# A change to a kernel

A Trainium2 kernel in Tile for eight cores. Each change is traced through the code before it is run; then its result is given, and at the end why.

## The inputs

From the reference program:

~~~python
D_MODEL = 1024
BATCH = 1
SEQ = 512
DEPTH = 2
GRID_W = 64
CTX_LEN = 256
HEAD_DIM = 64
A_HEADS = 8
A_KV_HEADS = 2
C_HEADS = 8
C_KV_HEADS = 2
WINDOW = 128
BLOCK = 128
BRANCH_WIDTH = A_HEADS * HEAD_DIM
B_WIDTH = BRANCH_WIDTH
CONV_W = 3
N_BRANCH = 3
N_MOD = 6
ROPE_THETA = 10000.0
PEER_HEADS = 8
N_KEYS = 128
N_EXPERTS = N_KEYS * N_KEYS
PEER_TOPK = 16
PEER_QDIM = 256
PEER_BLOCK = 128
IN_COLS = (A_HEADS + 2 * A_KV_HEADS + C_HEADS + 2 * C_KV_HEADS) * HEAD_DIM + 3 * B_WIDTH + N_BRANCH * D_MODEL
DEEPNORM_ALPHA = (2 * DEPTH) ** 0.25
DEEPNORM_BETA = (8 * DEPTH) ** -0.25
LN_EPS = 1e-6
RMS_EPS = 1e-6
NEG_INF = -1e30
ATTN_SCALE = HEAD_DIM ** -0.5
kernel_name = 'hybrid_dit_gqa_conv_swa_peer'
_drawn_inputs = setup_float32
def setup_float32(seed: int = 0) -> dict:
    key = jax.random.key(0)
    ks = jax.random.split(key, 21)
    L = DEPTH
    D = D_MODEL
    def nrm(k, shape, scale):
        return jax.random.normal(k, shape, jnp.float32) * scale
    return {
        'x': nrm(ks[0], (BATCH, SEQ, D), 1.0),
        'c': nrm(ks[1], (BATCH, D), 1.0),
        'ctx': nrm(ks[2], (BATCH, CTX_LEN, D), 1.0),
        'c_ctx': nrm(ks[3], (D,), 1.0),
        'w_mod': nrm(ks[4], (L, D, N_MOD * D), 0.5 * D ** -0.5),
        'b_mod': nrm(ks[5], (L, N_MOD * D), 0.02),
        'w_in': nrm(ks[6], (L, D, IN_COLS), D ** -0.5),
        'q_norm': 1.0 + nrm(ks[7], (L, HEAD_DIM), 0.02),
        'k_norm': 1.0 + nrm(ks[8], (L, HEAD_DIM), 0.02),
        'conv_w': nrm(ks[9], (L, CONV_W, B_WIDTH), CONV_W ** -0.5),
        'sink': nrm(ks[10], (L, C_HEADS), 0.5),
        'w_branch': nrm(ks[11], (L, N_BRANCH, BRANCH_WIDTH, D), DEEPNORM_BETA * BRANCH_WIDTH ** -0.5),
        'w_out': nrm(ks[12], (L, D, D), DEEPNORM_BETA * D ** -0.5),
        'ln1_g': 1.0 + nrm(ks[13], (L, D), 0.02),
        'ln1_b': nrm(ks[14], (L, D), 0.02),
        'w_pq': nrm(ks[15], (L, D, PEER_HEADS * PEER_QDIM), D ** -0.5),
        'sub_keys': nrm(ks[16], (L, PEER_HEADS, 2, N_KEYS, PEER_QDIM // 2), (PEER_QDIM // 2) ** -0.5),
        'u_tab': nrm(ks[17], (L, N_EXPERTS, D), D ** -0.5),
        'v_tab': nrm(ks[18], (L, N_EXPERTS, D), DEEPNORM_BETA * PEER_HEADS ** -0.5),
        'ln2_g': 1.0 + nrm(ks[19], (L, D), 0.02),
        'ln2_b': nrm(ks[20], (L, D), 0.02),
    }
def setup_float32(seed=0):
    import zlib
    import numpy as np
    out = dict(_drawn_inputs(seed))
    spreads = {}
    factors = {'ctx': 8.0, 'c_ctx': 7.128, 'b_mod': 7.952, 'q_norm': 8.0, 'k_norm': 8.0, 'sink': 64.0}
    for name, (base, spread) in spreads.items():
        noise = np.random.default_rng([zlib.crc32(name.encode()), seed]).standard_normal(out[name].shape)
        drawn = base * np.exp(spread * noise) if base else spread * noise
        out[name] = __import__('jax').numpy.asarray(drawn.astype(out[name].dtype))
    for name, factor in factors.items():
        out[name] = (out[name] * factor).astype(out[name].dtype)
    return out
def setup_inputs():
    return {k: jnp.asarray(v).astype(jnp.bfloat16) for k, v in setup_float32(0).items()}
~~~

## The kernel

This version passes the check below. Parts that the changes do not touch are left out, as marked.

~~~python
import numpy as np
import ml_dtypes
import concourse.bass as bass
from concourse import mybir
from concourse.kernels.custom_comms.mesh import tile_mesh_einops_device
dt = mybir.dt
A = mybir.AluOpType
F = mybir.ActivationFunctionType
X_AX = mybir.AxisListType.X
CORES = ("core_a", "core_b", "hbm")
GROUPS = [list(range(8))]
ALPHA = 4 ** 0.25
BF, HF, FP, I32 = dt.bfloat16, dt.float16, dt.float32, dt.int32
def input_shard_spec():
    return {
        "conv_w": (None, None, CORES),
        "sink": (None, CORES),
        "w_branch": (None, None, None, CORES),
        "w_pq": (None, None, CORES),
        "sub_keys": (None, CORES, None, None, None),
        "u_tab": (None, CORES, None),
        "v_tab": (None, CORES, None),
    }
def _tables():
# ... lines 25 to 30 left out
    for i in range(128):
        if (i % 32) < 16:
            rot[i + 16, i] = -1.0
        else:
            rot[i - 16, i] = 1.0
    k = np.arange(128)[None, :]
# ... lines 37 to 50 left out
    i7 = np.broadcast_to(np.tile(np.arange(128, dtype=np.int32), 2), (128, 256)).copy()
    return h16, b16, bias, i7
def kernel(tc, ins, outs):
    nc = tc.nc
    V, S, PE, SP = nc.vector, nc.scalar, nc.tensor, nc.sync
    pid = SP.partition_id()
    kvh = pid // 4
    def exch(out, in_, **kw):
        tile_mesh_einops_device(
            tc, out, in_, replica_groups=GROUPS, stream="a2a" if "rearrange" in kw else None, **kw
        )
    h16c, b16c, biasc, i7c = _tables()
# ... lines 63 to 65 left out
    with (
        tc.tile_pool(name="st", bufs=1) as st,
        tc.tile_pool(name="w2", bufs=2) as w2,
        tc.tile_pool(name="ps", bufs=2, space=bass.MemoryType.PSUM) as pp,
        tc.manual_schedule(engines={mybir.EngineType.PE}),
    ):
        def bS(shape, dtype=FP):
            return pp.tile(shape, dtype, name="S", tag="S")
        def bb(shape, dtype=FP):
            return pp.tile(shape, dtype, name="b", tag="b")
        def bh(shape, dtype=FP):
            return pp.tile(shape, dtype, name="h", tag="h")
        todo = []
        def fill(us):
            while us > 0 and todo:
                c, fn = todo.pop(0)
                fn()
                us -= c
        NROW = 102
        rows = st.tile([64, 128], BF, name="rows")
        nrow = st.tile([10, 128], BF, name="nrow")
        crow = st.tile([28, 128], BF, name="crow")
        oneb = st.tile([1, 128], BF, name="oneb")
        cb = st.tile([128, 640], BF, name="cb")
        iot = st.tile([128, 1024], BF, name="iot")
        win = st.tile([128, 8, 960], BF, name="win")
        wbr = st.tile([128, 2, 8, 128], BF, name="wbr")
        wpq = st.tile([128, 8, 256], BF, name="wpq")
        skr = st.tile([128, 2, 128], BF, name="skr")
        skT = st.tile([128, 2, 128], BF, name="skT")
        ch = st.tile([128, 1152], HF, name="ch")
        i7 = st.tile([128, 256], I32, name="i7")
        i7f = i7[:].bitcast(FP)
        sink = st.tile([128, 2], BF, name="sink")
        uTs = []
        def new_uT():
            uTs.append(st.tile([128, 8, 2048], BF, name="uT", tag="uT"))
        new_uT()
        Xg = [st.tile([128, 8, 384], HF, name=f"Xg{h}") for h in range(2)]
        xa = [st.tile([128, 8, 48], FP, name=f"xa{h}") for h in range(2)]
        hsend = [st.tile([128, 8, 48], HF, name=f"hsend{h}") for h in range(2)]
        cols = st.tile([128, NROW], FP, name="cols")
        modA = [st.tile([128, 8, 4], FP, name=f"modA{L}") for L in range(2)]
        modB = [st.tile([128, 8, 8], FP, name=f"modB{L}") for L in range(2)]
        coef = st.tile([128, 2, 2, 4, 16], FP, name="coef")
        csil = st.tile([128, 2, 8], HF, name="csil")
        alcol = st.tile([128, 64], FP, name="alcol")
        warm = st.tile([128, 1], FP, name="warm")
# ... lines 114 to 116 left out
        mlow = cb[:, 384:512]
        mup = cb[:, 512:640]
        iotR = iot[:].rearrange("p (i t) -> p i t", t=8)
        cosT = ch[:, 0:512]
        sinT = ch[:, 512:1024]
        rotm = ch[:, 1024:1152]
        one1 = st.tile([128, 64], HF, name="one1")
        def vtile(shape):
            return w2.tile(shape, BF, name="vt", tag="vt")
        def load_wmod(L, vs, held=None):
            t = vtile([128, 8, 128 * len(vs)])
            for i, v in enumerate(vs):
                if held is not None:
                    held(t[0:1, 0, 128 * i : 128 * i + 1])
            for i, v in enumerate(vs):
                SP.dma_start(
                    out=t[:, :, 128 * i : 128 * i + 128],
                    in_=ins["w_mod"][L, :, bass.ds(pid * 128 + 1024 * v, 128)].rearrange("(k p) c -> p k c", p=128),
                )
            return t
        def load_win(L, part):
            w = ins["w_in"]
            def go(c0, n, src):
                SP.dma_start(
                    out=win[:, :, c0 : c0 + n], in_=w[L, :, bass.ds(src, n)].rearrange("(k p) c -> p k c", p=128)
                )
            if part in (0, 5):
                go(128, 64, kvh * 64 + 512)
            if part in (0, 6):
                go(192, 64, kvh * 64 + 1280)
            if part in (0, 5, 6):
                pass
            elif part == 4:
                go(256, 64, kvh * 64 + 640)
                go(320, 64, kvh * 64 + 1408)
            elif part == 1:
                go(0, 64, pid * 64)
                go(64, 64, pid * 64 + 768)
            elif part == 2:
                go(384, 64, pid * 64 + 2560)
                go(448, 64, pid * 64 + 1536)
                go(512, 64, pid * 64 + 2048)
            else:
                for i in range(3):
                    go(576 + 128 * i, 128, pid * 128 + (3072 + 1024 * i))
        def hold(dst):
            nc.gpsimd.tensor_copy(dst, Xg[1][0:1, 0, 0 : dst.shape[-1]])
        def load_wbr(L):
            wb = ins["w_branch"]
            if L == 0:
                for b0 in (0, 64):
                    for q in range(2):
                        hold(wbr[b0 : b0 + 1, q, 0, 0:1])
            SP.dma_start(out=wbr[0:64, 0, :, :], in_=wb[L, 0].rearrange("(r p) c -> p r c", p=64))
            SP.dma_start(out=wbr[64:128, 0, :, :], in_=wb[L, 2].rearrange("(r p) c -> p r c", p=64))
            for b0 in (0, 64):
                SP.dma_start(out=wbr[b0 : b0 + 64, 1, :, :], in_=wb[L, 1].rearrange("(r p) c -> p r c", p=64))
        def load_pq(L):
            if L == 0:
                hold(wpq[0:1, 0, 0:1])
                hold(skr[0:1, 0, 0:1])
                hold(iot[0:1, 0:1])
                SP.dma_start(out=iot[:], in_=d_b16[:, 640:1664])
                hold(i7f[0:1, 0:1])
                SP.dma_start(out=i7[:], in_=d_i7[:, :])
            SP.dma_start(out=wpq[:], in_=ins["w_pq"][L].rearrange("(k p) c -> p k c", p=128))
            SP.dma_start(out=skr[:], in_=ins["sub_keys"][L, 0].rearrange("s n d -> n s d"))
        def load_wout(L):
            t = st.tile([128, 8, 1024], BF, name="wout", tag="big")
            for q in range(4):
                hold(t[0:1, 2 * q, 0:1])
            for q in range(4):
                SP.dma_start(
                    out=t[:, 2 * q : 2 * q + 2, :],
                    in_=ins["w_out"][L, 256 * q : 256 * q + 256, :].rearrange("(k p) c -> p k c", p=128),
                )
            return t
        uld = {}
        def u_load(L, i, n, t):
            for j in range(0, n, 2):
                if L == 0 and i < 8:
                    hold(t[0:1, j, 0:1])
                SP.dma_start(
                    out=t[:, j : j + 2, :],
                    in_=ins["u_tab"][L, (i + j) * 128 : (i + j) * 128 + 256, :].rearrange("(a p) d -> p a d", p=128),
                )
            for j in range(n):
                uld[L, i + j] = t[:, j, :]
        def u_unit(L, i):
            def f():
                if (L, i) not in uld:
                    u_load(L, i, 4, vtile([128, 4, 1024]))
                ur = uld[L, i]
                tp = bh([128, 8, 128], BF)
                for k in range(8):
                    PE.transpose(tp[:, k, :], ur[:, k * 128 : k * 128 + 128], ident)
                dst = uTs[L][:, :, i * 128 : i * 128 + 128]
                if i % 2 == 0:
                    V.tensor_copy(dst, tp[:])
                else:
                    S.copy(dst, tp[:])
            return (0.55, f)
        def sk_unit():
            def f():
                kp = bh([128, 2, 128], BF)
                for s in range(2):
                    PE.transpose(kp[:, s, :], skr[:, s, :], ident)
                V.tensor_copy(skT[:], kp[:])
            return (0.2, f)
        def mod_mm(L, wm, v0, nv, dst):
            mp = bh([128, nv, 2])
            for j in range(nv):
                for k in range(8):
                    PE.matmul(
                        mp[:, j, :], wm[:, k, j * 128 : j * 128 + 128], csil[:, :, k], start=(k == 0), stop=(k == 7)
                    )
            ms = st.tile([128, nv, 2], FP, name=f"ms{v0}{L}")
            o = 16 + 6 * L + v0
            V.tensor_tensor(ms[:], mp[:], cols[:, o : o + nv].unsqueeze(2).broadcast_to([128, nv, 2]), A.add)
            exch(dst[:], ms[:].rearrange("p j s -> p (j s)"), repeat="R p f -> S p R f")
            return ms
        def mvec(L, v):
            t, v = (modA[L], v) if v < 2 else (modB[L], v - 2)
            return t[:, :, 2 * v : 2 * v + 2].rearrange("p k s -> p s k")
        def lncol(L, w):
            o = 28 + 16 * w + 8 * L
            return cols[:, o : o + 8].unsqueeze(1).broadcast_to([128, 2, 8])
        def coefs(dst_a, dst_b, L, vsc, vsh, Lg, wg):
            da = dst_a.rearrange("p (s k) -> p s k", s=2)
            db = dst_b.rearrange("p (s k) -> p s k", s=2)
            V.tensor_scalar(da, mvec(L, vsc), 1.0, None, A.add)
            if Lg is None:
                V.tensor_copy(db, mvec(L, vsh))
            else:
                V.tensor_tensor(db, da, lncol(Lg, wg + 1), A.mult)
                V.tensor_tensor(db, db, mvec(L, vsh), A.add)
                V.tensor_tensor(da, da, lncol(Lg, wg), A.mult)
        SEG = ((0, 32), (32, 48))
        def cbc(c, seg, n):
            return c[:, seg * 8 : seg * 8 + 8].unsqueeze(2).broadcast_to([128, 8, n])
        def affine(out, inp, sc, bi, nh):
            tmp = w2.tile([128, 8, 48], FP, name="tmpf")
            for seg, (a, b) in enumerate(SEG):
                if b <= nh:
                    V.tensor_tensor(tmp[:, :, a:b], inp[:, :, a:b], cbc(sc, seg, b - a), A.mult)
                    V.tensor_tensor(out[:, :, a:b], tmp[:, :, a:b], cbc(bi, seg, b - a), A.add)
        def send_x(h, nh):
            src = hsend[h][:] if nh == 48 else hs32[h]
            exch(
                Xg[h][:, :, 0 : 8 * nh], src.rearrange("p k t -> p (k t)"), repeat="R p f -> S p R f",
            )
        hs32 = [
            t[:].rearrange("p k t -> p (k t)")[:, 0:256].rearrange("p (k t) -> p k t", t=32) for t in hsend
        ]
        def rsqrt(out, v, nm):
            n = v.shape[-1]
            y = w2.tile([128, n], FP, name=f"rq_y{nm}")
            t = w2.tile([128, n], FP, name=f"rq_t{nm}")
            V.tensor_scalar(y[:].bitcast(I32), v.bitcast(I32), -0.5, 1597463007.0, A.mult, A.add)
            for it in range(2):
                V.tensor_tensor(t[:], y[:], y[:], A.mult)
                V.scalar_tensor_tensor(t[:], t[:], -0.5, v, A.mult, A.mult)
                V.scalar_tensor_tensor(out if it == 1 else y[:], t[:], 1.5, y[:], A.add, A.mult)
        class LayerNorm:
            def __init__(self, h, y, gv, nh):
                self.h, self.nh = h, nh
                with tc.high_priority():
                    self.start(h, y, gv, nh)
            def start(self, h, y, gv, nh):
                self.r16 = w2.tile([128, 8, 48], HF, name="r16")
                self.sq = w2.tile([128, 8, 48], BF, name="sqt")
                tmp = w2.tile([128, 8, 48], FP, name="tmpf")
                for seg, (a, b) in enumerate(SEG):
                    if b <= nh:
                        V.tensor_tensor(tmp[:, :, a:b], y[:, :, a:b], cbc(gv, seg, b - a), A.mult)
                V.tensor_tensor(self.r16[:, :, :nh], tmp[:, :, :nh], xa[h][:, :, :nh], A.add)
                S.activation(self.sq[:, :, :nh], self.r16[:, :, :nh], F.Square)
            def stats(self):
                nh = self.nh
                sp = bb([128, 2, nh])
                for k in range(8):
                    PE.matmul(sp[:, 0, :], ones, self.r16[:, k, :nh], start=(k == 0), stop=(k == 7))
                for k in range(8):
                    PE.matmul(sp[:, 1, :], ones, self.sq[:, k, :nh], start=(k == 0), stop=(k == 7))
                with tc.high_priority():
                    self.moments(sp)
            def moments(self, sp):
                nh = self.nh
                self.m = w2.tile([128, 48], HF, name="st_m")
                v = w2.tile([128, 48], FP, name="st_v")
                q = w2.tile([128, 48], FP, name="st_q")
                self.r = w2.tile([128, 48], HF, name="st_r")
                V.tensor_copy(q[:, :nh], sp[:, 0, :])
                V.tensor_tensor(v[:, :nh], q[:, :nh], q[:, :nh], A.mult)
                V.scalar_tensor_tensor(v[:, :nh], sp[:, 1, :], 1e-6, v[:, :nh], A.add, A.subtract)
                V.tensor_copy(self.m[:, :nh], q[:, :nh])
                V.tensor_scalar(v[:, :nh], v[:, :nh], 1e-6, None, A.max)
                rsqrt(self.r[:, :nh], v[:, :nh], "ln")
            def finish(self, sc, bi, out, Lg, wg, residual):
# ... lines 316 to 318 left out
                if residual:
                    o = 8 * Lg + 16 * wg
                    with tc.high_priority(offset=-200):
                        tmp = w2.tile([128, 8, 48], FP, name="tmpf")
# ... lines 323 to 330 left out
            def normal(self, sc, bi, out):
                h, nh = self.h, self.nh
                mb = self.m[:, :nh].unsqueeze(1).broadcast_to([128, 8, nh])
                rb = self.r[:, :nh].unsqueeze(1).broadcast_to([128, 8, nh])
                n16 = w2.tile([128, 8, 48], HF, name="n16")
                V.tensor_tensor(n16[:, :, :nh], self.r16[:, :, :nh], mb, A.subtract)
                V.tensor_tensor(n16[:, :, :nh], n16[:, :, :nh], rb, A.mult)
                affine(out, n16, sc, bi, nh)
                return n16
# ... lines 340 to 343 left out
        S.dma_start(out=crow[8:16, :], in_=ins["c_ctx"][:].rearrange("(k p) -> k p", p=128))
        S.dma_start(out=cb[:, 0:128], in_=d_b16[:, 0:128])
# ... lines 346 to 350 left out
        xin = w2.tile([96, 1024], BF, name="xin", tag="P")
# ... lines 352 to 364 left out
        ce = st.tile([128, 16], FP, name="ce")
# ... lines 366 to 369 left out
        def behind(src, *dsts):
            for d in dsts:
                nc.gpsimd.tensor_copy(d, src)
        behind(ms0[0:1, 0, 0:1], *[win[0:1, 0, c : c + 1] for c in (192, 256, 320)])
        load_win(0, 6)
# ... lines 375 to 386 left out
        S.dma_start(out=sink[:], in_=ins["sink"][:, :].rearrange("l o -> o l").broadcast_to([128, 2]))
# ... lines 388 to 405 left out
        def mod1():
            a, b = load_wmod(1, (0, 1), hold), load_wmod(1, (2, 3, 4, 5), hold)
            def f():
                mod_mm(1, a, 0, 2, modA[1])
                mod_mm(1, b, 2, 4, modB[1])
            todo.insert(8, (2, f))
        def layer(L):
            last = L == 1
            nh = 32 if last else 48
            W = 8 * nh
            ng = nh // 16
# ... lines 417 to 419 left out
            K16 = st.tile([128, 768], HF, name="K16")
            Q16 = st.tile([128, 768], HF, name="Q16")
            Vt = st.tile([128, 6, 128], BF, name="Vt")
            ybs = st.tile([128, 384], BF, name="ybs")
            gate = [st.tile([128, 3, 384], HF, name=f"gate{h}") for h in range(2)]
            zt = st.tile([64, 772], HF, name="zt")
            ct = st.tile([64, 770], HF, name="ct", tag="q16")
            gbs = st.tile([64, 2, 384], HF, name="gbs")
            def proj(p, c0, n, h, w):
                for k in range(8):
                    PE.matmul(
                        p[0:n, 0 : 8 * w].rearrange("p (r t) -> p r t", t=w), win[:, k, c0 : c0 + n],
                        Xg[h][:, :, k * 48 : k * 48 + w], start=(k == 0), stop=(k == 7),
                    )
            class QK:
                def __init__(self, c0, h, dst, gcol, w):
                    self.h, self.dst, self.w = h, dst, w
                    p = bS([128, 384])
                    proj(p, c0, 128, h, w)
                    pv = p[:, : 8 * w].rearrange("p (r t) -> p r t", t=w)
                    self.sq = w2.tile([64, 384], BF, name="sq", tag="sq")
                    self.qn = w2.tile([128, 256], HF, name="qn")
# ... lines 442 to 447 left out
                    if w > 32:
# ... lines 449 to 452 left out
                        V.tensor_scalar(
                            self.dst[:, o : o + 128].rearrange("p (r t) -> p r t", t=16), pv[:, :, 32:48], gcol, None,
                            A.mult,
                        )
                def rope(self):
                    rp = bb([128, 256])
                    PE.matmul(rp[:], rotm, self.qn[:], start=True, stop=True)
                    sl = slice(256 * self.h, 256 * self.h + 256)
                    t2 = w2.tile([128, 256], HF, name="t2")
                    V.tensor_tensor(t2[:], rp[:], sinT[:, sl], A.mult)
                    V.tensor_tensor(self.qn[:], self.qn[:], cosT[:, sl], A.mult)
                    V.tensor_tensor(self.dst[:, sl], self.qn[:], t2[:], A.add)
                def norm(self):
                    n = self.w // 16
                    ss = bb([128, 4])
                    for j in range(n):
                        PE.matmul(
                            ss[:, j : j + 1], self.sq[:, 128 * j : 128 * j + 128], blk[0:64, 0:1], start=True, stop=True
                        )
                    v = w2.tile([128, 4], FP, name="rv")
                    V.tensor_scalar(v[:, :n], ss[:, :n], 1e-6, None, A.add)
                    self.rs = w2.tile([128, 4], FP, name="rs", bufs=4)
                    rsqrt(self.rs[:, :n], v[:, :n], "k")
                    self.nrs = w2.tile([128, 4], FP, name="nrs", bufs=4)
                    V.tensor_scalar(self.nrs[:, :n], self.rs[:, :n], -1.0, None, A.mult)
                    return self.rs
                def scale(self):
                    rb = bb([128, 384])
                    for j in range(3):
                        dg = w2.tile([128, 128], HF, name="dg")
                        V.tensor_scalar(dg[:], ident, self.rs[:, j : j + 1], None, A.mult)
                        PE.matmul(rb[0:64, 128 * j : 128 * j + 128], one1[:, 0:64], dg[:], start=True, stop=True)
                    for o, a, n in ((256 * self.h, 0, 256), (512 + 128 * self.h, 256, 128)):
                        V.tensor_tensor(
                            self.dst[0:64, o : o + n], self.dst[0:64, o : o + n], rb[0:64, a : a + n], A.mult
                        )
            kg = cols[:, 94 + L : 95 + L]
            qg = cols[:, 92 + L : 93 + L]
            VT = [None, None]
            def vproj(h):
                p = bh([128, 384])
                proj(p, 256, 128, h, 48)
                VT[h] = w2.tile([128, 384], BF, name="VT", tag="sqt")
                pv = p[:].rearrange("p (r t) -> p r t", t=48)
                S.copy(VT[h][:, 0:256].rearrange("p (r t) -> p r t", t=32), pv[:, :, 0:32])
                S.copy(VT[h][:, 256:384].rearrange("p (r t) -> p r t", t=16), pv[:, :, 32:48])
            def vtrans(h):
                vps = bb([128, 3, 128], BF)
                for j in range(3):
                    PE.transpose(vps[:, j, :], VT[h][:, j * 128 : j * 128 + 128], ident)
                V.tensor_copy(Vt[:, 2 * h : 2 * h + 2, :], vps[:, 0:2, :])
                V.tensor_copy(Vt[:, 4 + h, :], vps[:, 2, :])
            def conv_unit(h):
                def f():
                    p = bh([128, 384])
                    proj(p, 384, 128, h, nh)
                    xbs = w2.tile([64, 384], HF, name="xbs", tag="r16")
                    S.copy(xbs[:, :W], p[64:128, :W])
                    pv = p[0:64, :W].rearrange("p (r t) -> p r t", t=nh)
                    xv = xbs[:, :W].rearrange("p (r t) -> p r t", t=nh)
                    V.tensor_tensor(
                        zt[:, 1 + 256 * h : 257 + 256 * h].rearrange("p (r t) -> p r t", t=32), pv[:, :, 0:32],
                        xv[:, :, 0:32], A.mult,
                    )
                    if not last:
                        V.tensor_tensor(
                            zt[:, 515 + 128 * h : 643 + 128 * h].rearrange("p (r t) -> p r t", t=16), pv[:, :, 32:48],
                            xv[:, :, 32:48], A.mult,
                        )
                return (W / 240, f)
            def gb_unit(h):
                def f():
                    p = bh([128, 384])
                    proj(p, 512, 64, h, nh)
                    S.copy(gbs[:, h, :W], p[0:64, :W])
                return (W / 240, f)
            def conv_finish():
                cw = [cols[0:64, 96 + 3 * L + i : 97 + 3 * L + i] for i in range(3)]
                n = 512 if last else 770
                for j in (0, 513, 514, 771):
                    V.memset(zt[:, j : j + 1], 0.0)
                V.tensor_scalar(ct[:, :n], zt[:, 0:n], cw[0], None, A.mult)
                V.scalar_tensor_tensor(ct[:, :n], zt[:, 1 : n + 1], cw[1], ct[:, :n], A.mult, A.add)
                V.scalar_tensor_tensor(ct[:, :n], zt[:, 2 : n + 2], cw[2], ct[:, :n], A.mult, A.add)
                for h in range(2):
                    yv = ybs[64 * h : 64 * h + 64, :W].rearrange("p (r t) -> p r t", t=nh)
                    gv = gbs[:, h, :W].rearrange("p (r t) -> p r t", t=nh)
                    V.tensor_tensor(
                        yv[:, :, 0:32], gv[:, :, 0:32],
                        ct[:, 256 * h : 256 * h + 256].rearrange("p (r t) -> p r t", t=32), A.mult,
                    )
                    if not last:
                        V.tensor_tensor(
                            yv[:, :, 32:48], gv[:, :, 32:48],
                            ct[:, 514 + 128 * h : 642 + 128 * h].rearrange("p (r t) -> p r t", t=16), A.mult,
                        )
                exch(YB[:, :, :W], ybs[:, :W], repeat="R p f -> S p R f")
            def gate_unit(h, i):
                def f():
                    p = bh([128, 384])
                    proj(p, 576 + 128 * i, 128, h, nh)
                    S.activation(gate[h][:, i, :W], p[:, :W], F.Tanh, scale=0.5)
                return (W / 240, f)
            YB = st.tile([128, 8, 384], BF, name="YB", tag="six")
            if not last:
                k0 = QK(128, 0, K16, kg, 48)
                vproj(0)
                k0.norm()
                k0.rope()
                q0 = QK(0, 0, Q16, qg, nh)
                k1 = QK(128, 1, K16, kg, 48)
                ap = bb([128, 64], BF)
                PE.transpose(ap[:], rows[:], ident[0:64, 0:64])
                V.tensor_copy(cols[:, 28:92], ap[:])
                V.tensor_scalar(alcol[:], cols[:, 28:92], ALPHA, None, A.mult)
                k0.scale()
                q0.norm()
                q0.rope()
                vproj(1)
                k1.norm()
                k1.rope()
                q1 = QK(0, 1, Q16, qg, nh)
                conv_unit(0)[1]()
                k1.scale()
                vtrans(0)
                conv_unit(1)[1]()
                q1.norm()
                rq = [q0, q1]
                q1.rope()
                vtrans(1)
                gb_unit(0)[1]()
                mod_mm(0, wmB, 2, 4, modB[0])
                u_load(0, 4, 4, vtile([128, 4, 1024]))
                gb_unit(1)[1]()
                conv_finish()
                todo.extend([gate_unit(0, i) for i in range(3)])
                todo.extend([u_unit(0, i) for i in range(8)])
                spare = [sk_unit()] + [gate_unit(1, i) for i in range(3)] + [u_unit(0, i) for i in range(8, 16)]
            else:
                qk0 = {}
                def mk(nm, c0, dst, gcol, w):
                    def f():
                        qk0[nm] = QK(c0, 0, dst, gcol, w)
                    return (1.6, f)
                todo.extend(
                    [
                        mk("k", 128, K16, kg, 48), (1.6, lambda: vproj(0)), (0.1, lambda: qk0["k"].norm()),
                        (0.2, lambda: qk0["k"].rope()), mk("q", 0, Q16, qg, nh), conv_unit(0),
                        (0.3, lambda: qk0["k"].scale()), (0.1, lambda: qk0["q"].norm()),
                        (0.2, lambda: qk0["q"].rope()), gb_unit(0), (0.2, lambda: vtrans(0)),
                    ]
                    + [gate_unit(0, i) for i in range(3)]
                )
                yield
                rest, todo[:] = todo[:], []
                S.activation(warm[:], gate[0][:, 2, 0:1], F.Exp, scale=0.0)
                spare = [gate_unit(1, 0), u_unit(1, 12), gate_unit(1, 1), u_unit(1, 13), gate_unit(1, 2)]
                k1 = QK(128, 1, K16, kg, 48)
                vproj(1)
                k1.norm()
                k1.rope()
                q1 = QK(0, 1, Q16, qg, nh)
                conv_unit(1)[1]()
                k1.scale()
                q1.norm()
                rq = [qk0["q"], q1]
                q1.rope()
                gb_unit(1)[1]()
                conv_finish()
                vtrans(1)
                todo.extend([sk_unit()] + rest)
            YA = w2.tile([128, 2, 8, 384], BF, name="YA", tag="tw")
            wout = load_wout(L)
            class Att:
                def __init__(self, kind, i):
                    self.kind = kind
                    rs_ = slice(0, 64) if kind == "A" else slice(64, 128)
                    sp = bS([128, 1024])
                    q = Q16[rs_, i * 128 : i * 128 + 128]
                    kts = [4, 5]
                    if i >= 4:
                        PE.matmul(sp[:, 0:256], q, K16[rs_, 512:768], start=True, stop=True)
                    elif kind == "A":
                        kts = [0, 1, 2, 3, 4, 5]
                        PE.matmul(sp[:, 0:512], q, K16[rs_, 0:512], start=True, stop=True)
                        PE.matmul(sp[:, 512:768], q, K16[rs_, 512:768], start=True, stop=True)
                    else:
                        PE.matmul(sp[:, 0:256], q, K16[rs_, 512:768], start=True, stop=True)
                        for j in range(max(0, i - 1), min(3, i + 1) + 1):
                            o = 128 * len(kts)
                            PE.matmul(
                                sp[:, o : o + 128], q, K16[rs_, j * 128 : j * 128 + 128], start=True, stop=(j == i)
                            )
                            if j != i:
                                PE.matmul(sp[:, o : o + 128], ident, mlow if j < i else mup, start=False, stop=True)
                            kts.append(j)
                    n = 128 * len(kts)
                    self.kts, self.n = kts, n
                    m = n
                    if kind == "C":
                        m = n + 1
                        PE.matmul(sp[:, n:m], oneb[:], sink[0:1, L : L + 1], start=True, stop=True)
                    sm = w2.tile([128, 4], FP, name="sm", bufs=6)
                    self.sm = sm
                    V.tensor_reduce(sm[:, 0:1], sp[:, 0:m], X_AX, A.max)
                    qs = 1.0
                    if kind == "A":
                        j = 2 if i >= 4 else i % 2
                        qk_ = rq[i - 4 if i >= 4 else i // 2]
                        qs = qk_.rs[:, j : j + 1]
                        V.tensor_tensor(sm[:, 1:2], sm[:, 0:1], qk_.nrs[:, j : j + 1], A.mult)
                    else:
                        V.tensor_scalar(sm[:, 1:2], sm[:, 0:1], -1.0, None, A.mult)
                    P = w2.tile([128, 1024], BF, name="P", tag="P")
                    self.P = P
                    S.activation(P[:, :m], sp[:, :m], F.Exp, bias=sm[:, 1:2], scale=qs, accum_out=sm[:, 2:3])
                def rz(self):
                    V.reciprocal(self.sm[:, 3:4], self.sm[:, 2:3])
                    return self.sm[:, 3:4]
                def trans(self):
                    tp = bb([128, 768], BF)
                    for x in range(len(self.kts)):
                        PE.transpose(tp[:, x * 128 : x * 128 + 128], self.P[:, x * 128 : x * 128 + 128], ident)
                    self.PT = w2.tile([128, 1024], BF, name="PT", tag="PT", bufs=3)
                    n = self.n
                    if self.kind == "A":
                        V.tensor_copy(self.PT[:, :n], tp[:, :n])
                    else:
                        S.copy(self.PT[:, :n], tp[:, :n])
                def pv(self, yp):
                    base = 0 if self.kind == "A" else 64
                    for x, kt in enumerate(self.kts):
                        PE.matmul(
                            yp[:, base : base + 64], self.PT[:, x * 128 : x * 128 + 128], Vt[:, kt, base : base + 64],
                            start=(x == 0), stop=(x == len(self.kts) - 1),
                        )
            Ys = [w2.tile([128, 384], BF, name="Ys", tag="Ys") for h in range(2)]
            def pv(aa, cc):
                yp = bh([128, 128])
                aa.pv(yp)
                cc.pv(yp)
                yn = w2.tile([128, 128], BF, name="yn")
                V.tensor_scalar(yn[:, 0:64], yp[:, 0:64], aa.rz(), None, A.mult)
                V.tensor_scalar(yn[:, 64:128], yp[:, 64:128], cc.rz(), None, A.mult)
                return yn
            def put(h, i, yn):
                yt = bh([128, 128], BF)
                PE.transpose(yt[:], yn[:], ident)
                yv = Ys[h][:, :W].rearrange("p (r t) -> p r t", t=nh)
                if i < 4:
                    V.tensor_copy(
                        yv[:, 4 * (i % 2) : 4 * (i % 2) + 4, 0:32], yt[:].rearrange("p (r t) -> p r t", t=32)
                    )
                else:
                    V.tensor_copy(yv[:, :, 32:48], yt[:].rearrange("p (r t) -> p r t", t=16))
            def branch(h, between=None):
                sx = bS([128, 1024])
                pa, pc, pq_ = sx[:, 0:W], sx[:, 512 : 512 + W], bb([128, W])
                for r in range(8):
                    PE.matmul(pa, wbr[0:64, 0, r, :], YA[0:64, h, r, :W], start=(r == 0), stop=(r == 7))
                    PE.matmul(pc, wbr[64:128, 0, r, :], YA[64:128, h, r, :W], start=(r == 0), stop=(r == 7))
                if between:
                    between()
                hb = slice(64 * h, 64 * h + 64)
                for r in range(8):
                    PE.matmul(pq_[:], wbr[hb, 1, r, :], YB[hb, r, :W], start=(r == 0), stop=(r == 7))
                t0 = w2.tile([128, 384], BF, name="sq", tag="sq")
                t1 = w2.tile([128, 384], BF, name="m1", tag="sqt")
# ... lines 721 to 724 left out
                ms_ = w2.tile([128, 384], BF, name="ms_", tag="sq")
                V.tensor_tensor(ms_[:, :W], t0[:, :W], t1[:, :W], A.add)
                Mr = w2.tile([128, 384], BF, name="Mr", tag="Ys")
# ... lines 728 to 732 left out
            def mix_out(h, Mr):
                y = bb([128, 8, nh])
                for m in range(8):
                    for r in range(8):
                        PE.matmul(
                            y[:, m, :], wout[:, r, m * 128 : m * 128 + 128], Mr[:, r * nh : r * nh + nh],
                            start=(r == 0), stop=(r == 7),
                        )
                return LayerNorm(h, y, g1, nh)
            def mix_send(h, ln):
                dst = hs32[h] if last else hsend[h]
                ln.finish(c2a, c2b, dst, L, 0, True)
                send_x(h, nh)
            seq = [0, 1, 2, 3] if last else [0, 1, 4, 2, 3, 5]
            nhs = len(seq) // 2
            order = tc.manual_schedule(engines={mybir.EngineType.DVE, mybir.EngineType.Activation})
# ... lines 749 to 753 left out
            ns = len(seq)
            fa, fc = (0.3, 0.3) if last else (0.5, 0.5)
            prev, yn = None, None
            def put_send(i):
                put(i // nhs, seq[i], yn)
                if i == nhs - 1:
                    exch(YA[:, 0, :, :W], Ys[0][:, :W], repeat="R p f -> S p R f")
                    coefs(c2a, c2b, L, 4, 3, L, 0)
                    V.tensor_scalar(g1.rearrange("p (s k) -> p s k", s=2), mvec(L, 2), 0.5, None, A.mult)
                    V.tensor_copy(g2.rearrange("p (s k) -> p s k", s=2), mvec(L, 5))
                    if not last:
                        load_pq(0)
# ... lines 766 to 784 left out
            def finish_half():
                put(1, seq[-1], yn)
                exch(YA[:, 1, :, :W], Ys[1][:, :W], repeat="R p f -> S p R f")
            m0 = branch(0, finish_half)
            todo[:] = todo + spare
            fill(1.5)
            ln0 = mix_out(0, m0)
            fill(1.7)
            ln0.stats()
            mix_send(0, ln0)
            fill(2 if last else 0.5)
            Mr1 = branch(1)
            GH = [st.tile([128, 16, 384], BF, name="GH0", tag="GH0"), st.tile([128, 16, 384], BF, name="GH1", tag="big")]
            def queries(h):
                q16 = st.tile([128, 2, ng, 8, 16], HF, name="q16")
                for side in range(2):
                    p = bb([128, 8, nh])
                    for k in range(8):
# ... lines 803 to 805 left out
                        )
                    S.copy(
                        q16[:, side].rearrange("p j r t -> p r j t"), p[:].rearrange("p r (j t) -> p r j t", t=16)
                    )
                return q16
            def scores(q16):
                v16 = w2.tile([128, ng, 2, 16], FP, name="v16", tag="t2")
                for j in range(ng):
# ... lines 814 to 819 left out
                    pk = w2.tile([128, 2, 128], I32, name="pk")
                    pk2 = w2.tile([128, 2, 128], I32, name="pk2")
# ... lines 822 to 832 left out
            def select(v16):
                fl = v16[:].rearrange("p j s k -> p (j s) k")
                idx = st.tile([128, ng * 2, 16], I32, name="idx")
                V.tensor_scalar(idx[:], fl.bitcast(I32), 127, None, A.bitwise_and)
                df = st.tile([128, ng * 2, 16], FP, name="df")
                V.tensor_tensor(df[:], fl, fl[:, :, 0:1].broadcast_to([128, ng * 2, 16]), A.subtract)
                V.tensor_scalar(df[:], df[:], -15.5, 16.0, A.max, A.add)
                kq = st.tile([128, ng, 2, 16], I32, name="kq")
                V.tensor_scalar(kq[:].rearrange("p j s k -> p (j s) k"), df[:], 2048.0, None, A.mult)
                ix = idx[:].rearrange("p (j s) k -> p j s k", s=2)
                kk = st.tile([128, ng, 2, 16], I32, name="kk")
# ... lines 844 to 846 left out
                cand = st.tile([128, ng, 50], I32, name="cand")
                o = 0
                for a0, na, nb in ((0, 1, 16), (1, 1, 8), (2, 1, 5), (3, 1, 4), (4, 1, 3)):
                    nc.gpsimd.tensor_tensor(
                        cand[:, :, o : o + nb], kk[:, :, 0, a0 : a0 + 1].broadcast_to([128, ng, nb]),
                        kk[:, :, 1, 0:nb], A.add,
                    )
                    o += nb
                for b0 in range(2):
                    nc.gpsimd.tensor_tensor(
                        cand[:, :, o : o + 3], kk[:, :, 0, 5:8],
                        kk[:, :, 1, b0 : b0 + 1].broadcast_to([128, ng, 3]), A.add,
                    )
                    o += 3
                nc.gpsimd.tensor_tensor(
                    cand[:, :, o : o + 8], kk[:, :, 0, 8:16], kk[:, :, 1, 0:1].broadcast_to([128, ng, 8]), A.add
                )
                top = st.tile([128, ng, 16], I32, name="top")
# ... lines 865 to 870 left out
                ti = st.tile([128, 3, ng, 16], I32, name="ti")
# ... lines 872 to 874 left out
                Wt = w2.tile([128, ng, 3, 16], BF, name="Wt")
                for q in range(2):
                    V.tensor_copy(Wt[:, :, q, :], ti[:, q])
                kf = st.tile([128, ng, 16], FP, name="kf")
                V.tensor_copy(kf[:], ti[:, 2])
                kd = st.tile([128, ng, 16], FP, name="kd")
# ... lines 881 to 885 left out
                zs = st.tile([128, ng, 1], FP, name="zs")
# ... lines 887 to 890 left out
            def share(Wt):
# ... lines 892 to 894 left out
                wt = w2.tile([48, 8, 3, 16], BF, name="wt", tag="sq")
# ... lines 896 to 898 left out
                D = w2.tile([128, 3, 48], BF, name="D", tag="t2")
                if ng == 3:
                    src = wt[:].rearrange("p r j t -> p r (j t)")
                else:
                    src = wt[:, :, :ng].rearrange("p r j t -> p r (j t)")
                exch(D[:, :, :nh], src, rearrange="R (q k) S t -> S (R k) q t", sizes={"q": 3})
                return D
            def dense_group(D, Gs, j):
                ts = slice(8 * j, 8 * j + 8)
                o1 = w2.tile([128, 128, 8], BF, name="o1", tag="P")
                o2 = w2.tile([128, 128, 8], BF, name="o2", tag="PT", bufs=3)
                def bc(q):
                    return D[:, q, ts].unsqueeze(1).broadcast_to([128, 128, 8])
# ... lines 912 to 914 left out
                def mm():
                    gp = bS([128, 8, 128])
                    for t in range(8):
                        PE.matmul(gp[:, t, :], o2[:, :, t], o1[:, :, t], start=True, stop=True)
                    S.copy(Gs[:, :, :, ts].rearrange("p s i t -> p (s i) t"), gp[:].rearrange("p t i -> p i t"))
                return mm
            def dense_send(Gs):
                Gr = w2.tile([128, 8, 16, nh], BF, name="Gr", tag="tw")
                exch(
                    Gr[:].rearrange("p r i t -> p r (i t)"), Gs[:].rearrange("p s i t -> p s (i t)"),
                    rearrange="R p S f -> S p R f",
                )
                return Gr
            def h_unit(h, i):
                def f():
                    p = bh([128, W])
                    for k in range(8):
                        PE.matmul(
                            p[:].rearrange("p (r t) -> p r t", t=nh), uTs[L][:, k, i * 128 : i * 128 + 128],
                            Xg[h][:, :, k * nh : k * nh + nh], start=(k == 0), stop=(k == 7),
                        )
                    S.activation(GH[h][:, i, :W], p[:], F.Gelu)
                return (W / 240, f)
            def weigh(h, Gr):
                for i in range(16):
                    gv = GH[h][:, i, :W].rearrange("p (r t) -> p r t", r=8)
                    V.tensor_tensor(gv, gv, Gr[:, :, i, :], A.mult)
            def new_gs():
                return w2.tile([128, 8, 16, nh], BF, name="Gs", tag="tw")
# ... lines 944 to 946 left out
            ln1 = mix_out(1, Mr1)
            leftover = todo[:]
            todo[:] = leftover + [h_unit(0, i) for i in range(16)]
            fill(max(sum(c for c, _ in leftover), 1.5) + 0.2)
            ln1.stats()
# ... lines 952 to 956 left out
            qq = queries(1)
            todo.extend([h_unit(1, i) for i in range(16)])
            fill(2 * unit)
            vb = scores(qq)
# ... lines 961 to 996 left out
            if not last:
                coefs(c3a, c3b, 1, 1, 0, 0, 2)
            else:
                for seg in range(2):
                    V.tensor_copy(c3a[:, 8 * seg : 8 * seg + 8], cols[:, 28 + 32 + 8 : 28 + 32 + 16])
                    V.tensor_copy(c3b[:, 8 * seg : 8 * seg + 8], cols[:, 28 + 48 + 8 : 28 + 48 + 16])
            fs = w2.tile([128, 2, 8, 8, 48], BF, name="fs", tag="tw")
            fr = w2.tile([128, 2, 8, 8, 48], BF, name="fr", tag="tw")
            def fview(t, h):
                return t[:, h].rearrange("p r m t -> p (r m t)")[:, : 64 * nh].rearrange(
                    "p (r m t) -> p r m t", r=8, m=8
                )
            vpiece = []
            for mm in range(4):
                if mm == 2:
                    vbig = st.tile([128, 2, 16, 256], BF, name="vbig", tag="uT")
                vt = vtile([128, 16, 256])[:] if mm < 2 else vbig[:, mm - 2]
                if L == 1 and mm < 2:
                    hold(vt[0:1, 0, 0:1])
                SP.dma_start(
# ... lines 1017 to 1019 left out
            def out_piece(h, mm):
                vt = vpiece[mm]
                fv = fview(fs, h)
                for mi in range(2):
                    m = 2 * mm + mi
                    fp = bh([128, W])
                    for i in range(16):
# ... lines 1027 to 1029 left out
                        )
                    (V.tensor_copy if m % 2 else S.copy)(fv[:, :, m, :], fp[:].rearrange("p (r t) -> p r t", t=nh))
                if mm % 2 == 1:
                    q = mm // 2
# ... lines 1034 to 1038 left out
            def out_sum(h):
                fq = bb([128, 8, nh])
                for q in range(2):
                    for r in range(8):
                        PE.matmul(
                            fq[:, 4 * q : 4 * q + 4, :].rearrange("p m t -> p (m t)"), ident,
                            fview(fr, h)[:, r, 4 * q : 4 * q + 4, :].rearrange("p m t -> p (m t)"),
                            start=(r == 0), stop=(r == 7),
                        )
                return LayerNorm(h, fq, g2, nh)
            def out_send(h, ln):
# ... lines 1050 to 1053 left out
                xo = w2.tile([128, 8, 32], BF, name="xo", tag="qn")
                ln.finish(c3a, c3b, xo, 1, 2, False)
                def store():
# ... lines 1057 to 1060 left out
                    os_ = w2.tile([64, 512], BF, name="os_", tag="pk2")
                    V.tensor_copy(os_[:], op[:])
                    oa = w2.tile([64, 8, 512], BF, name="oa", tag="vt")
# ... lines 1064 to 1075 left out
            if not last:
                ust = st.tile([128, 6, 1024], BF, name="ust", tag="GH0")
# ... lines 1078 to 1090 left out
            if not last:
                new_uT()
                next(layers[1])
                front, todo[:] = todo[:], []
                us = [u_unit(1, i) for i in range(6)]
                while front or us:
                    todo.extend(us[:1] + front[:2])
                    us, front = us[1:], front[2:]
                fill(5)
# ... lines 1100 to 1104 left out
                u_load(1, 14, 2, st.tile([128, 2, 1024], BF, name="ust", tag="GH0"))
                todo.extend([u_unit(1, i) for i in (14, 15, 6, 7, 8, 9, 10, 11)])
            else:
                store0()
                l1 = out_sum(1)
# ... lines 1110 to 1116 left out
~~~

## The check

Each version is built for the chip and then run in the instruction-level simulator with its race detector on. The run must end, and the outputs must be finite and agree with the reference within bounds. A version can fail by a data race, a semaphore race, a deadlock, NaN or inf, wrong values, a read of memory that it has not written, or a refusal by the build. The simulator fills memory that was never written with NaN and refuses most reads of bytes that still belong to an earlier tile. Tile gives a tile its slot at its first write; tiles of one tag take their slots in the order in which the code first writes them, while other ready work may be reordered; a deadlock over slots is found when the kernel is built.

## Change 1, to the kernel above

~~~diff
--- before.py
+++ after.py
@@ -211,7 +211,9 @@
                 for k in range(8):
                     PE.transpose(tp[:, k, :], ur[:, k * 128 : k * 128 + 128], ident)
                 dst = uTs[L][:, :, i * 128 : i * 128 + 128]
-                if i % 2 == 0:
+                if i < 8 and L == 0:
+                    nc.gpsimd.tensor_copy(dst, tp[:])
+                elif i % 2 == 0:
                     V.tensor_copy(dst, tp[:])
                 else:
                     S.copy(dst, tp[:])
~~~

### Trace

1. The diff has one hunk, in `u_unit`. The evacuation of `tp` into `dst` gains a first arm: for `i < 8 and L == 0` the copy is `nc.gpsimd.tensor_copy(dst, tp[:])`; the VectorE and ScalarE arms remain for the other cases. Touched: the tile `tp` of tag "h", and `uTs[0][:, :, i*128 : i*128+128]` in SBUF. No shape, tag or index changes.

2. Where does `tp` live? `tp = bh([128, 8, 128], BF)`, and `bh` is `return pp.tile(shape, dtype, name="h", tag="h")`. The pool is `pp`, opened as `tc.tile_pool(name="ps", bufs=2, space=bass.MemoryType.PSUM) as pp`. One tile is 8 × 128 × 2 bytes = 2048 bytes per partition, exactly one PSUM bank. It is written by `PE.transpose(tp[:, k, :], ...)`, and TensorE writes only to PSUM, so the source of the new copy is certainly a PSUM operand.

3. Is the new arm reached? `todo.extend([u_unit(0, i) for i in range(8)])` in layer 0 creates the units for i = 0..7 with L = 0. First trip: i = 0, `0 < 8 and L == 0` holds, so GpSimd is named. Middle trip: i = 4, whose rows come from `u_load(0, 4, 4, ...)`; the same arm is taken. Last trip: i = 7, same arm. For i = 8..15 in `spare`, and for the `u_unit(1, i)` calls of layer 1, the condition is false and the old arms run. The closures are emitted by `fill`, or remain in `todo` until a later one: `todo[:] = todo + spare` keeps them, and `leftover = todo[:]` passes them on to a further `fill` of at least their summed cost. All eight are therefore traced into the kernel while it is being built.

4. Which engine executes the copy? The line spells `nc.gpsimd.tensor_copy`, a fixed engine and not `nc.any`, so nothing reroutes it. The Trainium skill's page on PSUM says GpSimd can neither read nor write PSUM, and that a GpSimd operation with a PSUM operand fails the back end's verifier with "GPSIMD Instructions cannot access PSUM". Here the input `tp[:]` is such an operand. This is an illegal operand whatever the schedule.

5. Do other GpSimd copies in the kernel contradict that? `hold` reads `Xg[1][0:1, 0, ...]`, and `behind(ms0[0:1, 0, 0:1], ...)` reads an SBUF tile of `st`; the destinations `win`, `wbr`, `wpq`, `skr`, `iot`, `i7f`, `t` and `vt` are in SBUF. The `nc.gpsimd.tensor_tensor` calls in `select` read `kk` and write `cand`, both from `st`. Every printed GpSimd operand is in SBUF, so none is a counterexample to the rule in step 4.

6. Is the destination itself sound? `uTs[0]` is a `st` tile `[128, 8, 2048]` in BF; the slice gives `[128, 8, 128]`, equal to the shape and dtype of `tp`. For i = 7 it covers columns 896 to 1023 of 2048, inside the bound. Its readers in `h_unit` use the same tile and the same columns, so Tile would derive the dependency from the writer, whatever its engine. Nothing is left unwritten by the change.

7. Does moving the copy off VectorE and ScalarE threaten the order of slots or create a race? The manual schedule names `PE` for the whole kernel and, for a part, `DVE` and `Activation`. The tag "h" has two slots, and a third `bh` tile waits for the release of one of the two before it, which depends on that tile's accessors, the GpSimd copy included where it has one. GpSimd also runs `hold` copies, which wait for `Xg[1]`; whether that delay could close a cycle with the PE order is not settled by the printed lines. The question matters only if the kernel gets through the build with its operand accepted.

8. Weighing: the sole fault that is certain is the PSUM source on GpSimd, eight times over, on every schedule. It is a static property of the instruction and so is met when the kernel is built, ahead of any simulated race, value or slot problem from step 7. The forecast is that the build refuses the kernel because an operand is in a memory that its engine cannot reach.

Verdict before the run: the build refuses it (chance of passing: 2 in 100).

### Result

The version was refused by the build.

~~~text
ValueError: I-730 (InstTensorCopy): ins[0], tensor 'h_721', is in PSUM, which the Pool engine (nc.gpsimd) cannot read or write, and the compiler refuses it. Issue this instruction on nc.vector or nc.scalar, or give it a tensor in SBUF
~~~

## Why change 1 failed

Another version passed the same check. Against the failing version:

~~~diff
--- before.py
+++ after.py
@@ -211,12 +211,8 @@
                 for k in range(8):
                     PE.transpose(tp[:, k, :], ur[:, k * 128 : k * 128 + 128], ident)
                 dst = uTs[L][:, :, i * 128 : i * 128 + 128]
-                if i < 8 and L == 0:
-                    nc.gpsimd.tensor_copy(dst, tp[:])
-                elif i % 2 == 0:
-                    V.tensor_copy(dst, tp[:])
-                else:
-                    S.copy(dst, tp[:])
+                V.tensor_copy(dst[:, 0:5, :], tp[:, 0:5, :])
+                S.copy(dst[:, 5:8, :], tp[:, 5:8, :])
             return (0.55, f)
         def sk_unit():
             def f():
@@ -587,9 +583,9 @@
                 u_load(0, 4, 4, vtile([128, 4, 1024]))
                 gb_unit(1)[1]()
                 conv_finish()
-                todo.extend([gate_unit(0, i) for i in range(3)])
-                todo.extend([u_unit(0, i) for i in range(8)])
-                spare = [sk_unit()] + [gate_unit(1, i) for i in range(3)] + [u_unit(0, i) for i in range(8, 16)]
+                for i in range(6):
+                    todo.extend([gate_unit(i // 3, i % 3), u_unit(0, i)])
+                spare = [sk_unit()] + [u_unit(0, i) for i in range(6, 16)]
             else:
                 qk0 = {}
                 def mk(nm, c0, dst, gcol, w):
@@ -608,7 +604,7 @@
                 yield
                 rest, todo[:] = todo[:], []
                 S.activation(warm[:], gate[0][:, 2, 0:1], F.Exp, scale=0.0)
-                spare = [gate_unit(1, 0), u_unit(1, 12), gate_unit(1, 1), u_unit(1, 13), gate_unit(1, 2)]
+                spare = [sk_unit()] + rest[3:] + [u_unit(1, i) for i in (12, 13)]
                 k1 = QK(128, 1, K16, kg, 48)
                 vproj(1)
                 k1.norm()
@@ -622,7 +618,8 @@
                 gb_unit(1)[1]()
                 conv_finish()
                 vtrans(1)
-                todo.extend([sk_unit()] + rest)
+                for i in range(3):
+                    todo.extend([gate_unit(1, i)] + rest[i : i + 1])
             YA = w2.tile([128, 2, 8, 384], BF, name="YA", tag="tw")
             wout = load_wout(L)
             class Att:
~~~

The added arm `if i < 8 and L == 0:` issues `nc.gpsimd.tensor_copy(dst, tp[:])`. Its source comes from `tp = bh([128, 8, 128], BF)`, and `bh` draws from `pp`, the pool opened with `space=bass.MemoryType.PSUM` and tag "h". The message names exactly that operand: `ins[0]`, tensor `h_721`, of an `InstTensorCopy` on the Pool engine. The deciding rule is stated by the message and agrees with the Trainium skill's page on PSUM: GpSimd can neither read nor write PSUM.

The call fixes the engine, so nothing reroutes it, and the units for i = 0 to 7 of layer 0 all take the arm. The build stops at one instruction, I-730; which unit that is the message does not say.

In the passing kernel the same tile was evacuated by `V.tensor_copy(dst, tp[:])` or `S.copy(dst, tp[:])`, whose engines may read PSUM. The first hunk of the other version removes the Pool arm and splits each copy: `tp[:, 0:5, :]` on VectorE and `tp[:, 5:8, :]` on ScalarE, 5 + 3 = 8 blocks. That cures the fault, because no Pool instruction touches `tp` any more.

On a chip. The build refuses this version, so no program exists and nothing reaches a chip.

The trace in hindsight. The forecast was right, and by the real cause. Step 2 placed `tp` in PSUM and step 4 fixed the copy on GpSimd; the message confirms both, naming the input operand `ins[0]` and its tensor `h_721`. Recounted: 8 × 128 × 2 = 2048 bytes is one bank, eight units meet the condition, and columns 896 to 1023 are right for i = 7. Step 7 left open whether GpSimd's `hold` copies could close a cycle over the two "h" slots; the build stopped at the operand, so that stays not run, and the other version has no Pool copy of `tp` to raise it. Step 5 speaks of printed GpSimd operands only, which the message neither widens nor contradicts.

To carry over. When a copy is moved to `nc.gpsimd`, trace each operand to its pool and check the memory space: a tile from a PSUM pool is refused there, however sound its shape and destination.
